# A change to a kernel

A Trainium2 kernel in raw Bass. Each change is traced through the code before it is run; then its result is given, and at the end why.

## The inputs

From the reference program:

~~~python
D_MODEL = 1024
BATCH = 1
SEQ = 256
DEPTH = 1
ML_HEADS = 4
ML_DQK = 128
ML_DV = 128
ML_W = ML_HEADS * ML_DQK
ML_CHUNK = 64
ML_CONV = 4
NSA_QH = 8
NSA_KVH = 2
NSA_DH = 64
NSA_GROUP = NSA_QH // NSA_KVH
NSA_W = NSA_QH * NSA_DH
NSA_KV_W = NSA_KVH * NSA_DH
CMP_BLOCK = 32
CMP_STRIDE = 16
CMP_HIDDEN = 256
SEL_BLOCK = 64
SEL_TOPN = 8
SEL_FORCE_BONUS = 1e4
WINDOW = 512
Q_BLOCK = 128
MEM_LEN = 256
MEM_HEADS = 4
MEM_DH = 128
MEM_W = MEM_HEADS * MEM_DH
N_EXPERTS = 32
TOP_K = 4
D_FF = D_MODEL
SWIGLU_ALPHA = 1.702
SWIGLU_LIMIT = 7.0
MOE_BLOCK = 256
N_BRANCH = 3
ROPE_THETA = 10000.0
EPS = 1e-6
NEG = -1e30
IN_SPLITS = (ML_W, ML_W, ML_HEADS * ML_DV, ML_HEADS * ML_DV, ML_HEADS, ML_HEADS,
             NSA_W, NSA_KV_W, NSA_KV_W, NSA_KV_W, NSA_KV_W, NSA_KV_W, NSA_KV_W, NSA_QH * 3,
             MEM_W, N_BRANCH * D_MODEL)
D_IN = sum(IN_SPLITS)
kernel_name = "hybrid_mlstm_nsa_memxattn_moe_block"
~~~

The reference program's inputs, by name, type and shape:

~~~text
x: float32 [1, 256, 1024]
mem: float32 [1, 256, 1024]
g_mix: float32 [1, 1024]
w_in: float32 [1, 1024, 6944]
ml_conv_w: float32 [1, 4, 1024]
ml_conv_b: float32 [1, 1024]
ml_b_i: float32 [1, 4]
ml_b_f: float32 [1, 4]
ml_g_out: float32 [1, 4, 128]
nsa_g_q: float32 [1, 64]
nsa_g_k: float32 [1, 3, 64]
cmp_pos_k: float32 [1, 32, 64]
cmp_w1_k: float32 [1, 32, 64, 256]
cmp_b1_k: float32 [1, 256]
cmp_w2_k: float32 [1, 256, 64]
cmp_pos_v: float32 [1, 32, 64]
cmp_w1_v: float32 [1, 32, 64, 256]
cmp_b1_v: float32 [1, 256]
cmp_w2_v: float32 [1, 256, 64]
g_mem: float32 [1, 1024]
w_mem_kv: float32 [1, 1024, 1024]
mem_g_q: float32 [1, 128]
mem_g_k: float32 [1, 128]
w_br_ml: float32 [1, 512, 1024]
w_br_nsa: float32 [1, 512, 1024]
w_br_mem: float32 [1, 512, 1024]
w_out: float32 [1, 1024, 1024]
g_ffn: float32 [1, 1024]
w_router: float32 [1, 1024, 32]
b_router: float32 [1, 32]
w_gu: float32 [1, 32, 1024, 2048]
b_gu: float32 [1, 32, 2048]
w_down: float32 [1, 32, 1024, 1024]
b_down: float32 [1, 32, 1024]
~~~

## The kernel

This version passes the check below. Parts that the changes do not touch are left out, as marked.

~~~python
from contextlib import ExitStack
import numpy as np
import concourse.bass as bass
from concourse import mybir
F32 = mybir.dt.float32
I32 = mybir.dt.int32
ALU = mybir.AluOpType
ACT = mybir.ActivationFunctionType
AX = mybir.AxisListType
P = 128
D = 1024
SEQ = 256
NT = SEQ // P
KT = D // P
# ... lines 15 to 18 left out
CMP_BLOCK, CMP_STRIDE, CMP_HID = 32, 16, 256
NCMP = (SEQ - CMP_BLOCK) // CMP_STRIDE + 1
CONV = 4
NE, TOPK = 32, 4
SLOT_TOK = 32
# ... lines 24 to 32 stand in the diff
UNSEL = -4096.0
WHOLE = 2.0 ** 23
C_MLQ, C_V, C_O, C_IF = 0, 1024, 1536, 2048
C_NQ, C_KCVC, C_NKV, C_NG, C_MQ, C_BR = 2056, 2568, 2824, 3336, 3360, 3872
NSLOT = 6
# ... lines 38 to 67 left out
        if h % 2 == 1:
            jobs += [f"nv{h // 2}"]
    jobs += [f"pn{x}" for x in four]
    jobs += ["wo00", "wo01", "wo10"]
    return jobs
# ... lines 73 to 79 stand in the diff
        BANK[name] = n % NB
# ... lines 81 to 87 stand in the diff
assert len(BANK) == len(JOBS)
def const_table():
    parts, at = {}, 0
    cols = []
    def add(name, a):
        nonlocal at
        full = np.zeros((P, a.shape[1]), np.float32)
        full[:a.shape[0]] = a
        parts[name] = (at, a.shape[1])
        at += a.shape[1]
        cols.append(full)
    p = np.arange(P)
    add("iota", np.tile(np.arange(ITEMS, dtype=np.float32), (P, 1)))
    add("pack", np.tile(np.float32(NE) ** np.arange(2, dtype=np.float32), (P, 1)))
    n = np.arange(NE)
    later = [m > PAD_AT for m in range(NE + 1)]
    add("later", np.tile(np.array(later[:NE] + later[1:], np.float32), (P, 1)))
    add("seat", np.tile(np.array(SEATS, np.float32), (P, 1)))
# ... lines 106 to 112 stand in the diff
    add("sum32", np.tile(np.eye(32, dtype=np.float32), (4, 1)))
    causal = np.where(p[None, :] > p[:, None], np.float32(NEG), np.float32(0)).astype(np.float32)
    add("mask256", np.concatenate([np.zeros((P, P), np.float32), causal], 1))
    add("upper", (p[:, None] <= p[None, :]).astype(np.float32))
    ends = np.arange(NCMP) * CMP_STRIDE + CMP_BLOCK - 1
    ok = np.stack([ends[None, :] <= (p + P * i)[:, None] for i in range(NT)], 1)
    add("cmp01", ok.astype(np.float32).reshape(P, -1))
    add("cmpadd", np.where(ok, np.float32(0), np.float32(NEG)).astype(np.float32).reshape(P, -1))
    add("sum4", np.tile(np.eye(32, dtype=np.float32), (4, 1)))
    half = DH // 2
    inv = np.power(10000.0, (-np.arange(half, dtype=np.float32) / np.float32(half)).astype(np.float64))
    inv = inv.astype(np.float32)
    def rope(pos):
        ang = (pos.astype(np.float32)[:, None] * inv[None, :]).astype(np.float64)
        return np.cos(ang).astype(np.float32), np.sin(ang).astype(np.float32)
# ... lines 128 to 131 left out
    c, s = rope(np.tile(ends, KVH))
    add("cosc", c)
    add("sinc", s)
    add("mhalf", np.full((P, 8), -0.5, np.float32))
    add("ident", np.eye(P, dtype=np.float32))
    add("slots", np.tile(np.arange(SLOT_TOK, dtype=np.float32), (P, 2)))
    add("ones", np.ones((P, P), np.float32))
    return np.concatenate(cols, 1), parts
# ... lines 140 to 147 left out
def hybrid_layer(nc, A, const, out):
    with ExitStack() as ctx:
        def sb(name, *shape, dt=F32):
            return ctx.enter_context(nc.sbuf_tensor(name, list(shape), dt))
        sems = {}
        def S(name):
            if name not in sems:
                sems[name] = ctx.enter_context(nc.semaphore(name))
            return sems[name]
        pieces = [("sp_", 3712), (None, 512), ("uT", 2048), ("ring", NSLOT * SLOT), ("qk", 2048), ("vo", 2056),
                  ("cp", 8 * (SEQ + 3)), ("nqr", 1024), ("nkv", NT * 512), ("bg1", 2048), ("bg0", 2048), ("x_sb", 2048), ("mT", 2048),
# ... lines 159 to 161 left out
        assert spare >= 0
        pieces += [(None, spare), ("cst", CONST.shape[1] - LATE), ("gcol", KT)]
        mem = sb("mem", P, sum(n for _, n in pieces))
        where, a = {}, 0
        for name, n in pieces:
            where[name] = mem[:, a:a + n]
            a += n
        sp_, qk, vo, mT, cp, nqr, bg0, bg1 = [where[x] for x in ("sp_", "qk", "vo", "mT", "cp", "nqr", "bg0", "bg1")]
        kcv, vcol, bcg, cst, gcol = [where[x] for x in ("kcv", "vcol", "bcg", "cst", "gcol")]
        st = sb("st", P, 160)
        qk = qk.rearrange("p (j t) -> p j t", j=8)
        ring = where["ring"].rearrange("p (s n) -> p s n", n=SLOT)
        slots_at = [LOOP_SP + SLOT * (n + 1) for n in range(10)] + [LOOP_SP, SLOT_LAST]
        slot = [mem[:, a:a + SLOT] for a in slots_at]
        uT = where["uT"].rearrange("p (k t) -> p k t", k=KT)
        x_sb = where["x_sb"].rearrange("p (i d) -> p i d", i=NT)
        nkv = where["nkv"].rearrange("p (i n) -> p i n", i=NT)
        gsb = where["gsb"].rearrange("p (i n) -> p i n", i=NT)
        wr = where["wr"].rearrange("p (k n) -> p k n", k=KT)
        bif = where["bif"][0:4, :]
        late = sp_[:, 192:192 + LATE]
        route = sp_[:, 1232:2176]
        sc = sb("sc", P, 2048)
# ... lines 185 to 191 stand in the diff
        w_full = [S(f"w_full{i}") for i in range(NSLOTS)]
        def C(name):
            a, n = CPART[name]
            return late[:, a:a + n] if a < LATE else cst[:, a - LATE:a - LATE + n]
        def bank(job):
            return banks[BANK[job]]
        def arrived(eng, job):
            eng.wait_ge(bank_full[BANK[job]], TURN[job] + 1)
        def read(ins, job):
            return ins.then_inc(bank_free[BANK[job]], 1)
        def was_read(eng, job):
            eng.wait_ge(bank_free[BANK[job]], TURN[job] + 1)
        def mid(ap, n):
            return ap.unsqueeze(1).to_broadcast([ap.shape[0], n, ap.shape[1]])
        def last(ap, n):
            return ap.unsqueeze(2).to_broadcast([ap.shape[0], ap.shape[1], n])
        ident = C("ident")
        ones = C("ones")
# ... lines 210 to 216 left out
        x1T = [a.rearrange("p (k t) -> p k t", t=SEQ) for a in (mq[:, 0:512], sp_[:, 640:1152], sc[:, 1024:2048])]
# ... lines 218 to 248 left out
        gws = sp_[:, 1312:1312 + SEQ]
# ... lines 250 to 260 left out
        assert 192 + LATE + NE <= 640
# ... lines 262 to 264 left out
        xgT, xg_next = [sp_[:, 384 + 512 * n:896 + 512 * n].rearrange("p (c n) -> p c n", c=KT) for n in range(2)]
# ... lines 266 to 270 left out
        brow_in = (S("brow_even"), S("brow_odd"))
        lg = route[:, 0:64].rearrange("p (i e) -> p i e", i=NT)
        top = route[:, 64:80].rearrange("p (i e) -> p i e", i=NT)
        sel = route[:, 80:144].rearrange("p (i e) -> p i e", i=NT)
# ... lines 275 to 280 left out
        nit = route[0:32, 276:277]
# ... lines 282 to 285 left out
        cntc = route[0:32, 416:416 + SEQ // SLOT_TOK - 1]
        over = route[0:32, 456:456 + NE]
# ... lines 288 to 295 left out
        first, end = ends[:, 0:1], ends[:, 1:2]
        before = route[0:1, 752:752 + NE]
        nlast = route[0:1, 786:787]
# ... lines 299 to 302 left out
        BG, BX, BH = banks[4], banks[5], [banks[6], banks[7]]
# ... lines 304 to 306 left out
        w_gu, b_gu, w_dn = A["w_gu"][0], A["b_gu"][0], A["w_down"][0]
# ... lines 308 to 330 left out
        def _(sp):
# ... lines 332 to 352 left out
            for n, (name, _) in enumerate(CHUNKS):
# ... lines 354 to 373 left out
                if n == 1:
# ... lines 375 to 378 left out
                    sp.dma_start(gcol, A["g_ffn"][0].rearrange("(p c) -> p c", c=KT)).then_inc(S("gcol_in"), 16)
# ... lines 380 to 400 left out
            for e in range(2):
                sp.dma_start(strips(brow[e]), b_gu[e:e + 1, :].rearrange("o (s n) -> (o s) n", s=4)).then_inc(brow_in[e], 16)
# ... lines 403 to 409 left out
                arrived(sp, f"wo{q - 3}1")
                load_chunk(sp, 0, q, False)
            arrived(sp, "lT")
            load_chunk(sp, 1, 5, True)
# ... lines 414 to 429 stand in the diff
                        for h, sem in ((0, w_full[SLOT_ODD_LAST]), (1, S("last_half"))):
                            o = SLOT // 2 * h
                            src = w_dn[ahead].rearrange("(p r) n -> p (r n)", p=P)[:, SLOT + o:SLOT + o + SLOT // 2]
# ... lines 433 to 444 stand in the diff
            sp.wait_ge(S("out_done"), 16 * 2 * NT)
        @block.gpsimd
        def _(pool):
            powers = [0]
            def power(ap, half="mhalf"):
                powers[0] += 1
                pool.wait_ge(S("mean_ready"), powers[0])
                nc.gpsimd.tensor_tensor(ap, ap, C(half)[0:ap.shape[0], 0:ap.shape[1]], ALU.pow).then_inc(S("rstd_done"), 1)
# ... lines 453 to 470 left out
        def _(pe):
            at = [0]
            def begin(job):
                assert JOBS[at[0]] == job, (job, JOBS[at[0]])
                at[0] += 1
                if TURN[job] >= 1:
                    pe.wait_ge(bank_free[BANK[job]], TURN[job])
                return banks[BANK[job]]
            def done(mm, job):
                mm.then_inc(bank_full[BANK[job]], 1)
# ... lines 481 to 484 left out
            def transposes(job, parts):
                b = begin(job)
                for o, a in parts:
                    mm = nc.tensor.transpose(b[0:a.shape[1], o:o + a.shape[0]], a, ident[0:a.shape[0], 0:a.shape[0]])
                done(mm, job)
            def tiles(a):
                return [a[:, k, :] for k in range(KT)]
            def natural(jobs, w, n, src=tiles(uT), kt=KT, c0=0):
                for i, job in jobs:
                    b = begin(job)
# ... lines 495 to 497 left out
                    done(mm, job)
# ... lines 499 to 512 left out
            both = [begin("mk0"), begin("mk1")]
            def mk_part(n, i):
# ... lines 515 to 518 left out
                if n == 3:
                    done(mm, f"mk{i}")
# ... lines 521 to 528 left out
            b = begin("vec2T")
            done(nc.tensor.transpose(b[:, 0:VROWS], vec, ident[0:VROWS, 0:VROWS]), "vec2T")
# ... lines 531 to 788 left out
            for hh in range(2):
                for j in range(2):
                    job = f"pn{hh}{j}"
                    b = begin(job)
# ... lines 793 to 798 left out
                    done(mm, job)
            mg = tiles(mergedT)
            def wo(hh, i):
                w = slot3(f"wo{hh}", KT, 512)
                b = begin(f"wo{hh}{i}")
# ... lines 804 to 806 left out
                done(mm, f"wo{hh}{i}")
# ... lines 808 to 819 left out
            b = begin("lT")
            for k in range(KT):
# ... lines 822 to 825 left out
                mm = nc.tensor.matmul(b[32 * g:32 * g + 32, 0:SEQ], wr[:, k, :], a, start=k < 4, stop=k >= 4)
            done(mm, "lT")
            was_read(pe, "lT")
            pe.wait_ge(S("late_in"), 32)
            b = begin("lg")
            for i in range(NT):
                mm = nc.tensor.matmul(b[:, NE * i:NE * i + NE], lTs[:, P * i:P * i + P], C("sum32"), start=True, stop=True)
            done(mm, "lg")
# ... lines 834 to 840 left out
            def bias(n, row):
                for s in range(4):
                    p = 32 * s
                    mm = nc.tensor.matmul(BH[n][p:p + 32, :], ones[p:p + 1, 0:32], brow[row][p:p + 1, :],
                                          start=False, stop=False, skip_group_check=True)
                mm.then_inc(S("brow_used"), 1)
            def trunk_turns(n_slot):
                return TRUNK_TURNS[n_slot] if n_slot < NSLOT else 0
            def landed(q, e, odd):
                n_slot = slot_no(q, odd)
                pe.wait_ge(w_full[n_slot], e * 8 + (8 if odd else 16 * (trunk_turns(n_slot) + 1)))
                return slot[n_slot]
            def up(q, e, n, odd):
                w = landed(q, e, odd).rearrange("p (c n) -> p c n", c=2)
                for c in range(2):
                    k = 2 * q + c
                    if k == 5:
                        pe.wait_ge(brow_in[odd], e * 8 + (8 if odd else 16))
                    for s in range(4):
                        mm = nc.tensor.matmul(BH[n][32 * s:32 * s + 32, :], xgT[:, k, 32 * n:32 * n + 32],
                                              w[:, c, 512 * s:512 * s + 512], start=k == 0, stop=k == KT - 1,
                                              skip_group_check=True)
                mm.then_inc(S("gu_done"), 1)
# ... lines 864 to 874 left out
                keep_x1(i, hh)
            pe.wait_ge(S("sel_ready"), 1)
            b = begin("rank")
            nc.tensor.matmul(b[:, 0:NE], C("strict"), sel[:, 0, :], start=True, stop=True)
# ... lines 879 to 909 stand in the diff
            pe.wait_ge(S("wts_ready"), 1)
# ... lines 911 to 918 stand in the diff
            for i in range(NT):
                o = ITEMS * i
                nc.tensor.matmul(b[:, o:o + ITEMS], rTs[:, P * i:P * i + P], Eit, start=True, stop=False)
# ... lines 922 to 930 stand in the diff
            def item_weights():
                b = begin("itw")
                for i in range(NT):
                    mm = nc.tensor.matmul(b[:, ITEMS * i:ITEMS * i + ITEMS], wTs[0:NE, P * i:P * i + P], Eit,
                                          start=True, stop=True)
                done(mm, "itw")
                assert at[0] == len(JOBS)
            def gather(j):
                pe.wait_ge(S("G_ready"), j + 1)
                for c in range(KT):
                    mm = gather_part(BX, c, 64 * c, Gm.rearrange("p i g n -> p i (g n)"))
                mm.then_inc(S("g_full"), 1)
# ... lines 943 to 948 left out
            def last_down():
                down(0, NE - 1, 1)
                w = landed(5, NE - 1, 1).rearrange("p (r n) -> p r n", r=4)
                for r in range(4):
# ... lines 953 to 955 left out
                    for hh in range(2):
                        mm = nc.tensor.matmul(BG[64 * hh + 32 * two:64 * hh + 32 * two + 32, :], actT[:, o:o + 32],
# ... lines 958 to 979 left out
            def down(d, e, odd):
                w = landed(4 + d, e, odd).rearrange("p (r n) -> p r n", r=4)
                for r in range(4):
                    o, two = 32 * (4 * d + r), r % 2
                    for hh in range(2):
                        mm = nc.tensor.matmul(BG[64 * hh + 32 * two:64 * hh + 32 * two + 32, :], actT[:, o:o + 32],
# ... lines 986 to 988 left out
            def both_down(e, odd):
                for d in range(2):
                    down(d, e, odd)
# ... lines 992 to 996 left out
            def pair(j, first=False):
                pack = pe.value_load(idx[0:1, bass.ds(j + AT_PACK, 1)], min_val=0, max_val=NE ** 3 - 1)
                left, right, before = pack & 31, (pack >> 5) & 31, pack >> 10
                i = j * 2
                def two_up(e, n):
                    def work(odd):
                        up(0, e, n, odd)
                        up(1, e, n, odd)
                    either(e, work)
                def third_up(e, n):
                    def work(odd):
                        up(2, e, n, odd)
                        bias(n, odd)
                    either(e, work)
                if not first:
                    pe.wait_ge(S("x_live"), j * 2 + 1)
                    two_up(left, 0)
                    pe.wait_ge(S("act_turned"), i)
                    pe.wait_ge(S("y_evac"), i - 1)
                    either(before, lambda odd: down(0, before, odd))
                    pe.wait_ge(S("x_live"), j * 2 + 2)
# ... lines 1018 to 1045 stand in the diff
            pe.wait_ge(S("y_evac"), last_pair * 2 + 1)
            pe.wait_ge(S("st_evac"), last_pair + 1)
            left_scatter()
            pe.wait_ge(S("act_turned"), last_pair * 2 + 2)
            last_down()
            warm(BH[0], 1, x2[:, 0, 0:128])
            right_scatter(last_pair + 1)
        @block.scalar
        def _(act):
# ... lines 1055 to 1075 left out
            for i in range(NT):
                job, r = f"mk{i}", st[:, 8 + i:9 + i]
                arrived(act, job)
                nc.scalar.activation(mkv[:, i, 0:512], bank(job)[:, :], ACT.Copy, scale=r)
                read(nc.scalar.activation(sqA[:, i, :], bank(job)[:, :], ACT.Square, scale=r), job)
            for i in range(NT):
                job = f"mv{i}"
                arrived(act, job)
                read(nc.scalar.activation(mkv[:, i, 512:1024], bank(job)[:, :], ACT.Copy, scale=st[:, 8 + i:9 + i]), job)
# ... lines 1085 to 1088 left out
            for n in range(4):
                copy(f"qk{n}", pre[:, 2 * n:2 * n + 2, 3:3 + SEQ],
# ... lines 1091 to 1095 left out
            copy("gw", gws, bank("gw")[:, 0:SEQ])
# ... lines 1097 to 1103 left out
            nc.scalar.activation(r_B, r_B, ACT.Exp, scale=-1.0).then_inc(S("act_rows"), 1)
            act.wait_ge(S("act_rows"), 1)
            nc.scalar.activation(r_B, r_B, ACT.Ln, bias=1.0).then_inc(S("act_rows"), 1)
            def mem_exp(h):
# ... lines 1108 to 1110 left out
                for i in range(NT):
                    ins = nc.scalar.activation(Pm[h % 2][:, i, :], bank(f"ms{h}")[:, 256 * i:256 * i + 256], ACT.Exp,
                                               bias=st[:, 32 + 2 * h + i:33 + 2 * h + i],
# ... lines 1114 to 1142 left out
            def ml_exp(h):
                was_read(act, f"MB{h}")
                nc.scalar.activation(Dt, Dt, ACT.Exp, scale=-1.0).then_inc(S("ml_exp"), 1)
# ... lines 1146 to 1180 left out
            for n, job in enumerate(("hkT", "hvT")):
                arrived(act, job)
                for f in range(2):
                    s = bank(job)[:, 32 * f:32 * f + 30]
                    col = vcol[:, 56 + 2 * n + f:57 + 2 * n + f]
                    nc.scalar.activation(hid[:, n, f, :], s, ACT.Identity, bias=col)
                    ins = nc.scalar.activation(hsg[:, n, f, :], s, ACT.Sigmoid, bias=col)
# ... lines 1188 to 1195 left out
            def nsa_exp(h):
# ... lines 1197 to 1200 left out
                for a, n, c in segs:
                    ins = nc.scalar.activation(s[:, a:a + n], s[:, a:a + n], ACT.Exp, bias=st[:, o + c:o + c + 1],
# ... lines 1203 to 1226 left out
            nc.scalar.activation(st[0:1, 124:125], st[0:1, 64:65], ACT.Exp, scale=0.0)
            def keep_normed(i):
                act.wait_ge(S("rstd_done"), 17 + i)
                nc.scalar.activation(x2[:, i, :].rearrange("p (c d) -> p d c", c=KT), x_sb[:, i, :].rearrange("p (d c) -> p d c", c=KT),
                                     ACT.Copy, scale=st[:, 12 + i:13 + i]).then_inc(S("x2_ready"), 1)
            for i in range(NT):
# ... lines 1233 to 1236 left out
                if i == 1:
                    copy("lT", lTs, bank("lT")[:, 0:SEQ])
                keep_normed(i)
            act.wait_ge(S("top_ready"), 1)
            nc.scalar.activation(st[:, 120:122], top[:, :, 0], ACT.Copy, scale=-1.0).then_inc(S("lg_nmax"), 1)
            act.wait_ge(S("lg_nmax"), 1)
            act.wait_ge(S("cmp_ready"), 1)
            for i in range(NT):
                ins = nc.scalar.activation(lg[:, i, :], lg[:, i, :], ACT.Exp, bias=st[:, 120 + i:121 + i])
            ins.then_inc(S("lg_exp"), 1)
            arrived(act, "rT")
            nc.scalar.activation(rTs, bank("rT")[0:NE, 0:256], ACT.Copy).then_inc(S("ranks_turned"), 1)
            copy("rT", wTs, bank("rT")[:, 256:512])
            def gates(i):
                act.wait_ge(S("g_clip"), i + 1)
                nc.scalar.activation(sg, gt, ACT.Sigmoid, scale=ALPHA).then_inc(S("g_sig"), 1)
            def results(i, n, last=False):
                act.wait_ge(S("down_done"), i * 2 + 2)
                ins = nc.scalar.activation(y_sb[64 * n:64 * n + 64, 0:512], BG[0:64, :], ACT.Copy)
                if not last:
                    ins = nc.scalar.activation(y_sb[64 * n:64 * n + 64, 512:1024], BG[64:P, :], ACT.Copy)
# ... lines 1258 to 1261 left out
            def pair(j, first=False):
                if not first:
                    results(j * 2 - 1, 1)
                gates(j * 2)
                results(j * 2, 0)
# ... lines 1267 to 1273 stand in the diff
            act.wait_ge(S("left_scattered"), 1)
            nc.scalar.activation(STs[0:64, :], STs[64:P, :], ACT.Copy).then_inc(S("weights_low"), 1)
            results(last_pair * 2 + 1, 1, last=True)
            for i in range(NT):
# ... lines 1278 to 1282 left out
        def _(dve):
            V = nc.vector
            counts = {}
            def step(ins, name="dve"):
                counts[name] = counts.get(name, 0) + 1
                ins.then_inc(S(name), 1)
                dve.wait_ge(S(name), counts[name])
            def step_read(ins, job):
                read(ins, job)
                was_read(dve, job)
# ... lines 1293 to 1296 left out
            step(V.memset(rank_it[:, :, ITEMS:], UNSEL))
            step(V.memset(vaug[:, :, :, P:P + 1], 1.0), "ones_col")
            def turned_in(name, dst, g0):
                for i in range(NT):
                    for h in range(2):
                        job = f"{name}{i}{h}"
                        arrived(dve, job)
                        read(V.tensor_tensor(dst[:, 4 * h:4 * h + 4, P * i:P * i + P],
                                             bank(job)[:, :].rearrange("p (k t) -> p k t", k=4),
                                             last(vcol[:, g0 + 4 * h:g0 + 4 * h + 4], P), ALU.mult), job)
            arrived(dve, "vecT")
            step_read(V.tensor_copy(vcol[:, 0:8], bank("vecT")[:, 0:8]), "vecT")
# ... lines 1309 to 1317 left out
            step_read(V.tensor_copy(vcol[:, 8:8 + VROWS], bank("vec2T")[:, 0:VROWS]), "vec2T")
# ... lines 1319 to 1325 left out
            def head_norm(x, ss, g, hd, sq, nh):
                step(V.tensor_reduce(ss, sq, AX.X, ALU.add))
                rstd(ss, ss, hd)
                step(V.tensor_tensor(x, x, last(ss, hd), ALU.mult))
# ... lines 1330 to 1337 left out
            for n in range(2):
                for j in range(4 * n, 4 * n + 4):
                    was_read(dve, f"qk{j // 2}")
                    step(V.tensor_scalar(qk[:, j, :], pre[:, j, 0:SEQ], vcol[:, 16 + j:17 + j], vcol[:, 48 + j:49 + j],
                                         ALU.mult, ALU.add))
                    for a in range(1, CONV):
                        col = vcol[:, 16 + 8 * a + j:17 + 8 * a + j]
                        ins = V.scalar_tensor_tensor(out=qk[:, j, :], in0=pre[:, j, a:a + SEQ], scalar=col, in1=qk[:, j, :],
# ... lines 1346 to 1358 left out
            step_read(V.scalar_tensor_tensor(out=r_g, in0=bank("gif")[0:4, 0:256], scalar=bif[:, 0:1], in1=r_B,
# ... lines 1360 to 1384 left out
            def rope(dst, src, cos, sin, nh):
# ... lines 1386 to 1392 left out
                for d in dst:
                    ins = V.tensor_tensor(d[:, :, 0:32], a, b, ALU.subtract)
# ... lines 1395 to 1397 left out
                for d in dst:
                    ins = V.tensor_tensor(d[:, :, 32:64], a, b, ALU.add)
# ... lines 1400 to 1431 left out
            for i in range(NT):
                ins = V.tensor_tensor(hml[:, i], num[:, :, i, 0:P], last(st[:, 152 + 4 * i:156 + 4 * i], P), ALU.mult)
# ... lines 1434 to 1481 left out
            def nsa_mask(h):
# ... lines 1483 to 1489 left out
                step_read(V.tensor_tensor(s1, bank(f"sA{h}")[:, :].rearrange("p (b m) -> p b m", b=2),
                                          mid(C("mask256"), 2), ALU.add), f"sA{h}")
                arrived(dve, f"sB{h}")
                V.tensor_tensor(s0, bank(f"sB{h}")[:, 0:256].rearrange("p (b m) -> p b m", b=2),
                                mid(C("mask256")[:, P:256], 2), ALU.add)
                step_read(V.tensor_tensor(sc_, bank(f"sB{h}")[:, 256:286], C("cmpadd"), ALU.add), f"sB{h}")
                V.tensor_reduce(st[:, o + 4:o + 6], s1, AX.X, ALU.max)
                V.tensor_reduce(st[:, o + 1:o + 3], s0, AX.X, ALU.max)
                step(V.tensor_reduce(st[:, o:o + 6].rearrange("p (i b) -> p i b", i=2)[:, :, 0],
                                     sc_.rearrange("p (i n) -> p i n", i=2), AX.X, ALU.max))
                step(V.tensor_scalar(st[:, o:o + 6], st[:, o:o + 6], -1.0, None, ALU.mult), "nsa_nmax")
            def nsa_weights(h):
# ... lines 1502 to 1504 left out
                step(V.tensor_tensor(sc_, sc_, C("cmp01"), ALU.mult))
                c3 = st[:, o:o + 6].rearrange("p (i b) -> p i b", i=2)
                step(V.tensor_reduce(c3[:, :, 0], sc_.rearrange("p (i n) -> p i n", i=2), AX.X, ALU.add))
# ... lines 1508 to 1513 left out
                V.tensor_tensor(s1, s1, last(st[:, o + 4:o + 6], 256), ALU.mult)
                V.tensor_tensor(s0, s0, last(st[:, o + 1:o + 3], P), ALU.mult)
# ... lines 1516 to 1535 left out
            def x1_part(hh, i):
# ... lines 1537 to 1539 left out
                step_read(V.tensor_tensor(xs, xs, bank(job)[:, :], ALU.add), job)
            for hh, i in ((0, 0), (0, 1), (1, 0)):
                x1_part(hh, i)
            for h in range(2):
# ... lines 1544 to 1547 left out
                for i in range(NT):
                    job = f"xT{i}{h}"
                    arrived(dve, job)
                    for dst, k, n in ((x1T[0], 0, 2), (x1T[1], 2, 2)) if h == 0 else ((x1T[2], 4, 4),):
                        ins = V.tensor_tensor(dst[:, :, P * i:P * i + P],
                                              bank(job)[:, P * (k % 4):P * (k % 4 + n)].rearrange("p (k t) -> p k t", k=n),
                                              last(vcol[:, 92 + k:92 + k + n], P), ALU.mult)
# ... lines 1555 to 1558 left out
            arrived(dve, "lg")
            for i in range(NT):
                ins = V.scalar_tensor_tensor(out=lg[:, i, :], in0=bank("lg")[:, NE * i:NE * i + NE], scalar=st[:, 12 + i:13 + i],
                                             in1=b_r, op0=ALU.mult, op1=ALU.add)
            step_read(ins, "lg")
            for i in range(NT):
                ins = V.max(top[:, i, :], lg[:, i, :])
            step(ins, "top_ready")
            for i in range(NT):
                V.tensor_scalar(sel[:, i, :], lg[:, i, :], top[:, i, TOPK - 1:TOPK], None, ALU.is_gt)
                ins = V.tensor_scalar(eqv[:, i, :], lg[:, i, :], top[:, i, TOPK - 1:TOPK], None, ALU.is_equal)
            step(ins, "cmp_ready")
            step(V.tensor_reduce(ngt, sel, AX.X, ALU.add))
            for i in range(NT):
                ins = V.tensor_tensor_scan(cum[:, i, :], ones[:, 0:NE], eqv[:, i, :], ngt[:, i:i + 1], ALU.mult, ALU.add)
            step(ins)
            for i in range(NT):
                ins = V.scalar_tensor_tensor(out=cum[:, i, :], in0=cum[:, i, :], scalar=float(TOPK), in1=eqv[:, i, :],
                                             op0=ALU.is_le, op1=ALU.mult)
            step(ins)
            step(V.tensor_tensor(sel, sel, cum, ALU.add), "sel_ready")
            dve.wait_ge(S("lg_exp"), 1)
            wts = w_it[:, :, 0:NE]
# ... lines 1582 to 1588 stand in the diff
            for i in range(NT):
                V.scalar_tensor_tensor(out=Gm[:, i, 0, :], in0=C("slots")[:, 0:SLOT_TOK], scalar=bank("rank")[:, NE * i:NE * i + 1],
                                       in1=sel[:, i, 0:1].to_broadcast([P, SLOT_TOK]), op0=ALU.is_equal, op1=ALU.mult
# ... lines 1592 to 1618 stand in the diff
            step(V.tensor_scalar(whole, total, 0.5, WHOLE, ALU.mult, ALU.add))
            step(V.scalar_tensor_tensor(out=pad, in0=whole, scalar=-WHOLE, in1=half, op0=ALU.add, op1=ALU.not_equal))
            V.scalar_tensor_tensor(out=pairs, in0=pad, scalar=0.5, in1=half, op0=ALU.mult, op1=ALU.add)
            step(V.scalar_tensor_tensor(out=starts, in0=C("later")[0:NE, :], scalar=pad, in1=bank("first")[0:NE, 0:2 * NE],
                                        op0=ALU.min, op1=ALU.add))
            step_read(V.scalar_tensor_tensor(out=before[:, 0:NE - 1], in0=starts[0:1, 0:NE - 1], scalar=float(NE),
                                             in1=bank("first")[0:1, 97:96 + NE], op0=ALU.mult, op1=ALU.add), "first")
            step(V.tensor_copy(idx[0:1, 0:NE - 1], before[:, 0:NE - 1]), "order_ready")
            V.tensor_scalar(nlast, pairs[0:1, :], -1.0, None, ALU.add)
            step(V.tensor_tensor(picked, starts.rearrange("p (a n) -> p a n", a=2), mid(Hs, 2), ALU.mult))
            step(V.tensor_reduce(ends, picked, AX.X, ALU.add))
            k = C("iota")[0:NE, 0:ITEMS]
# ... lines 1631 to 1637 stand in the diff
            step(V.tensor_copy(rank_it[:, :, 0:ITEMS], bank("it")[:, 0:2 * ITEMS].rearrange("p (i k) -> p i k", i=2)))
            def of_pair(table, j, n):
                return table[:, :, bass.ds(j * 2, 2)].unsqueeze(3).to_broadcast([P, NT, 2, n])
            def slots(n):
                return C("slots")[:, 0:n].unsqueeze(1).unsqueeze(1).to_broadcast([P, NT, 2, n])
# ... lines 1643 to 1649 left out
            seat_row = bank("it")[0:1, 2 * ITEMS:3 * ITEMS].rearrange("p (j g) -> p j g", g=2)
            step(V.tensor_tensor(packs, seat_row, mid(C("pack")[0:1, :], PAIRS), ALU.mult))
            step(V.tensor_reduce(packed, packs, AX.X, ALU.add))
            step_read(V.scalar_tensor_tensor(out=packed[:, 1:], in0=seat_row[:, 0:PAIRS - 1, 1], scalar=float(NE * NE),
                                             in1=packed[:, 1:], op0=ALU.mult, op1=ALU.add), "it")
            step(V.tensor_copy(idx[0:1, AT_PACK:AT_PACK + PAIRS], packed), "idx_ready")
            def go_live(half):
                V.tensor_copy(xgT[:, 4 * half:4 * half + 4, :], xg_next[:, 4 * half:4 * half + 4, :]).then_inc(S("x_live"), 1)
            def activate(i, n, live=False):
                dve.wait_ge(S("gu_done"), i * 4 + 4)
                h = BH[n][:, :].rearrange("p (f two) -> p f two", two=2)
                g, u = gt, ut
                V.tensor_scalar(g, h[:, :, 0], LIMIT, None, ALU.min).then_inc(S("g_clip"), 1)
                V.tensor_scalar(u, h[:, :, 1], -LIMIT, LIMIT, ALU.max, ALU.min).then_inc(S("u_clip"), 1)
                if live:
                    go_live(1)
                dve.wait_ge(S("g_sig"), i + 1)
                V.tensor_tensor(g, g, sg, ALU.mult).then_inc(S("gs_done"), 1)
                dve.wait_ge(S("u_clip"), i + 1)
                dve.wait_ge(S("gs_done"), i + 1)
                V.scalar_tensor_tensor(out=ar.rearrange("p (r f) -> p f r", r=8), in0=u.rearrange("p (f r) -> p f r", r=8), scalar=1.0,
                                       in1=g.rearrange("p (f r) -> p f r", r=8), op0=ALU.add, op1=ALU.mult).then_inc(S("act_ready"), 1)
# ... lines 1672 to 1679 stand in the diff
                if not final:
                    onehot(j + 2)
                weighted(j)
                if not final:
                    dve.wait_ge(S("g_evac"), j + 1)
# ... lines 1685 to 1691 stand in the diff
            V.tensor_tensor(xgT[:, :, 32:64], BX[:, :].rearrange("p (c n) -> p c n", c=KT)[:, :, 32:64], last(gcol, 32),
                            ALU.mult).then_inc(S("x_right"), 1)
            onehot(1)
            pair(0, first=True)
            with dve.Fori(1, last_pair) as j:
                pair(j)
            pair(last_pair, final=True)
            dve.wait_ge(S("down_done"), last_pair * 4 + 4)
            V.tensor_copy(y_sb[0:64, 512:1024], BG[64:P, :]).then_inc(S("last_y"), 1)
# ... lines 1701 to 1703 left out
_INS = ["x", "mem", "g_mix", "w_in", "ml_conv_w", "ml_conv_b", "ml_b_i", "ml_b_f", "ml_g_out", "nsa_g_q", "nsa_g_k",
        "cmp_pos_k", "cmp_w1_k", "cmp_b1_k", "cmp_w2_k", "cmp_pos_v", "cmp_w1_v", "cmp_b1_v", "cmp_w2_v", "g_mem",
        "w_mem_kv", "mem_g_q", "mem_g_k", "w_br_ml", "w_br_nsa", "w_br_mem", "w_out", "g_ffn", "w_router", "b_router",
        "w_gu", "b_gu", "w_down", "b_down"]
def kernel(**inputs):
# ... lines 1709 to 1712 left out
    for name in _INS:
        a = np.ascontiguousarray(inputs[name])
        arrays[f"in_{name}"] = a
        A[name] = nc.dram_tensor(f"in_{name}", a.shape, mybir.dt.from_np(a.dtype), kind="ExternalInput").ap()
    arrays["shape_consts"] = CONST
    const = nc.dram_tensor("shape_consts", CONST.shape, F32, kind="ExternalInput").ap()
    out = nc.dram_tensor("out", (1, SEQ, D), F32, kind="ExternalOutput").ap()
# ... lines 1720 to 1722 left out
~~~

## The check

Each version is built for the chip and then run in the instruction-level simulator with its race detector on. The run must end, and the outputs must be finite and agree with the reference within bounds. A version can fail by a data race, a semaphore race, a deadlock, NaN or inf, wrong values, a read of memory that it has not written, or a refusal by the build. The simulator fills memory that was never written with NaN and refuses most reads of bytes that still belong to an earlier tile.

## Change 1, to the kernel above

~~~diff
--- before.py
+++ after.py
@@ -24,9 +24,10 @@
 ITEMS = NE + SEQ * TOPK // SLOT_TOK
 PAIRS = ITEMS // 2
 PAD_AT = 27
-SEATS = [0, 1, 16, 8, 24, 12, 20, 28, 4, 22, 26, 6, 30, 10, 18, 14, 2, 3, 27, 5, 11, 19, 13, 21, 29, 23, 7, 25, 9, 15, 17, 31]
-assert sorted(SEATS) == list(range(NE))
-AT_PACK, AT_LAST = NE, NE + PAIRS
+PINNED = 3
+SEATS = [0, 1, 2, 16, 8, 24, 12, 20, 28, 4, 22, 26, 6, 30, 10, 18, 14, 3, 27, 5, 11, 19, 13, 21, 29, 23, 7, 25, 9, 15, 17, 31]
+assert sorted(SEATS) == list(range(NE)) and SEATS[:PINNED] == list(range(PINNED))
+AT_PACK, AT_LAST, AT_TURN = NE, NE + PAIRS, NE + PAIRS + 1
 EPS = 1e-6
 NEG = -1e30
 LIMIT, ALPHA = 7.0, 1.702
@@ -73,7 +74,7 @@
 JOBS = job_order()
 NB = 8
 X1 = ["xT00", "xT10", "wo11", "xT01", "xT11"]
-TAIL = ["lT", "lg", "rank", "count", "first", "rT", "it", "itw"]
+TAIL = ["lT", "lg", "rank", "items", "count", "first", "rT", "it", "itw"]
 BANK, TURN = {}, {}
 for n, name in enumerate(JOBS + X1 + TAIL):
     if n < len(JOBS):
@@ -81,7 +82,7 @@
     elif name == "wo11":
         BANK[name] = 0
     else:
-        BANK[name] = {"xT00": 5, "xT10": 6, "xT01": 7, "xT11": 4, "lT": 5, "lg": 6, "rank": 5, "count": 7,
+        BANK[name] = {"xT00": 5, "xT10": 6, "xT01": 7, "xT11": 4, "lT": 5, "lg": 6, "rank": 5, "items": 5, "count": 7,
                       "first": 7, "rT": 7, "it": 5, "itw": 4}[name]
     TURN[name] = sum(BANK[other] == BANK[name] for other in list(BANK)[:-1])
 JOBS += X1 + TAIL
@@ -106,7 +107,7 @@
     add("seen", (p[:, None] - NE).astype(np.float32))
     add("nhalf", np.full((P, 1), -0.5, np.float32))
     add("full", np.tile(np.arange(SLOT_TOK, SEQ, SLOT_TOK, dtype=np.float32), (P, 1)))
-    key = (NE - 1 - n + np.where(n == 0, 1 << 20, 0) + np.where(n == 1, 1 << 19, 0)).astype(np.float32)
+    key = (NE - 1 - n + np.where(n < PINNED, 1 << (20 - np.minimum(n, PINNED)), 0)).astype(np.float32)
     add("key", np.tile(key, (P, 1)))
     add("strict", (p[:, None] < p[None, :]).astype(np.float32))
     add("scale", np.full((P, NE), float(NE), np.float32))
@@ -185,7 +186,7 @@
         mq = sb("mq", P, 2048)
         rank_it = sb("rank_it", P, NT, ITEMS + 2)
         w_it = sb("w_it", P, NT, ITEMS)
-        idx = sb("idx", 1, AT_LAST + 1, dt=I32)
+        idx = sb("idx", 1, AT_TURN + 1, dt=I32)
         banks = [ctx.enter_context(nc.psum_tensor(f"bank{i}", [P, 512], F32)) for i in range(NB)]
         bank_full = [S(f"bank_full{i}") for i in range(NB)]
         bank_free = [S(f"bank_free{i}") for i in range(NB)]
@@ -414,16 +415,15 @@
             sp.wait_ge(S("x1_kept"), 1)
             sp.wait_ge(S("x2_ready"), 2)
             load_chunk(sp, 1, 3, True)
-            def load_round(n, odd, final=False):
-                turn = sp.value_load(idx[0:1, bass.ds(n, 1)], min_val=0, max_val=NE * ITEMS - 1)
-                f, ahead = sp.snap(sp.to_reg(turn >> 5)), sp.snap(sp.to_reg(turn & 31))
+            def load_round(f, ahead, odd, final=False):
                 for q in range(4):
                     sp.wait_ge(S("gu_done"), f * 4 + (q + 1))
                     load_chunk(sp, ahead, q, not odd)
                     if q == 2:
                         sp.wait_ge(S("brow_used"), f + 1)
                         sp.dma_start(strips(brow[not odd]),
-                                     b_gu[bass.ds(ahead, 1), :].rearrange("o (s n) -> (o s) n", s=4)).then_inc(brow_in[not odd], 16)
+                                     (b_gu[ahead:ahead + 1, :] if final is None else b_gu[bass.ds(ahead, 1), :]
+                                      ).rearrange("o (s n) -> (o s) n", s=4)).then_inc(brow_in[not odd], 16)
                 for q in (4, 5):
                     sp.wait_ge(S("down_done"), f * 2 + (q - 3))
                     if q == 5 and final:
@@ -433,12 +433,16 @@
                             sp.dma_start(slot[SLOT_ODD_LAST][:, o:o + SLOT // 2], src).then_inc(sem, 16)
                     else:
                         load_chunk(sp, ahead, q, not odd)
+            def ordered_round(n, odd, final=False):
+                turn = sp.value_load(idx[0:1, bass.ds(n, 1)], min_val=0, max_val=NE * ITEMS - 1)
+                load_round(sp.snap(sp.to_reg(turn >> 5)), sp.snap(sp.to_reg(turn & 31)), odd, final)
+            sp.wait_ge(S("first_turn"), 1)
+            load_round(sp.value_load(idx[0:1, AT_TURN:], min_val=0, max_val=SEQ // SLOT_TOK - 1), PINNED - 1, True, final=None)
             sp.wait_ge(S("order_ready"), 1)
             with sp.Fori(0, NE // 2 - 2) as r:
-                load_round(r * 2 + 1, True)
-                load_round(r * 2 + 2, False)
-            load_round(NE - 3, True)
-            load_round(NE - 2, False, final=True)
+                ordered_round(r * 2 + 2, False)
+                ordered_round(r * 2 + 3, True)
+            ordered_round(NE - 2, False, final=True)
             for i in range(NT):
                 sp.wait_ge(S("left_out"), i + 1)
                 sp.dma_start(out_t[:, i, 0:512], x2[:, i, 0:512]).then_inc(S("out_done"), 16)
@@ -879,31 +883,34 @@
             nc.tensor.matmul(b[:, NE:2 * NE], ones, sel[:, 0, :], start=True, stop=False)
             done(nc.tensor.matmul(b[:, NE:2 * NE], C("strict"), sel[:, 1, :], start=False, stop=True), "rank")
             keep_x1(1, 1).then_inc(S("x1_kept"), 1)
-            b = begin("count")
-            key, scale = C("key")[0:1, :], C("scale")
-            for i in range(NT):
-                nc.tensor.matmul(b[0:NE, 0:NE], scale, sel[:, i, :], start=i == 0, stop=False)
-            nc.tensor.matmul(b[0:NE, 0:NE], ones[0:1, 0:NE], key, start=False, stop=True)
-            for i in range(NT):
-                nc.tensor.matmul(b[0:NE, 32:33], sel[:, i, :], scale[:, 0:1], start=i == 0, stop=False)
-            nc.tensor.matmul(b[0:NE, 32:33], key, ones[0:1, 0:1], start=False, stop=True)
-            for i in range(NT):
-                mm = nc.tensor.matmul(b[0:NE, 33:34], sel[:, i, :], ones[:, 0:1], start=i == 0, stop=i == NT - 1)
-            done(mm, "count")
-            pe.wait_ge(S("x2_ready"), 2)
-            pe.wait_ge(S("G_left"), 2)
             def left_gather(h):
                 for c in range(4 * h, 4 * h + 4):
                     mm = gather_part(BG, c, 32 * c, Gm[:, :, 0, :])
                 mm.then_inc(S("left_full"), 1)
+            pe.wait_ge(S("x2_ready"), 2)
+            pe.wait_ge(S("G_left"), 2)
             left_gather(0)
+            b = begin("items")
+            for i in range(NT):
+                mm = nc.tensor.matmul(b[0:NE, 0:1], sel[:, i, :], ones[:, 0:1], start=i == 0, stop=i == NT - 1)
+            done(mm, "items")
+            b = begin("count")
+            key, scale = C("key")[0:1, :], C("scale")
+            for i in range(NT):
+                nc.tensor.matmul(b[0:NE, 0:NE], scale, sel[:, i, :], start=i == 0, stop=False)
+            nc.tensor.matmul(b[0:NE, 0:NE], ones[0:1, 0:NE], key, start=False, stop=True)
+            for i in range(NT):
+                nc.tensor.matmul(b[0:NE, 32:33], sel[:, i, :], scale[:, 0:1], start=i == 0, stop=False)
+            done(nc.tensor.matmul(b[0:NE, 32:33], key, ones[0:1, 0:1], start=False, stop=True), "count")
+            was_read(pe, "lg")
+            pe.wait_ge(S("x_live"), 1)
+            up(0, 0, 0, 0)
+            up(1, 0, 0, 0)
             pe.wait_ge(S("seats_ready"), 1)
             b = begin("first")
             nc.tensor.matmul(b[0:1, 96:96 + NE], C("seen")[0:NE, :], Hs, start=True, stop=True)
             done(nc.tensor.matmul(b[0:NE, 0:2 * NE + 1], nit.to_broadcast([NE, NE]), AA, start=True, stop=True), "first")
-            was_read(pe, "lg")
-            pe.wait_ge(S("x_live"), 1)
-            up(0, 0, 0, 0)
+            left_gather(1)
             b = begin("rT")
             for i in range(NT):
                 nc.tensor.transpose(b[0:NE, P * i:P * i + P], rank_it[:, i, 0:NE], ident)
@@ -911,8 +918,9 @@
             for g in range(4):
                 nc.tensor.matmul(b[32 * g:32 * g + 32, 256:384], w_it[:, g // 2, 0:NE], ident, start=True, stop=True)
             done(nc.tensor.matmul(b[0:NE, 384:512], w_it[:, 1, 0:NE], ident, start=True, stop=True), "rT")
-            left_gather(1)
-            up(1, 0, 0, 0)
+            pe.wait_ge(S("x_live"), 2)
+            up(2, 0, 0, 0)
+            bias(0, 0)
             pe.wait_ge(S("ranks_turned"), 1)
             pe.wait_ge(S("items_ready"), 1)
             b = begin("it")
@@ -922,9 +930,7 @@
                 nc.tensor.matmul(b[:, o:o + ITEMS], ones[0:NE, :], Ait, start=False, stop=True)
             mm = nc.tensor.matmul(b[0:1, 2 * ITEMS:3 * ITEMS], seat, Eit, start=True, stop=True)
             done(mm, "it")
-            pe.wait_ge(S("x_live"), 2)
-            up(2, 0, 0, 0)
-            bias(0, 0)
+            up(3, 0, 0, 0)
             was_read(pe, "rT")
             pe.wait_ge(S("bdn_in"), 16 * 4)
             add_b_down()
@@ -1018,28 +1024,28 @@
                     third_up(left, 0)
                     either(before, lambda odd: down(1, before, odd))
                     either(left, lambda odd: up(3, left, 0, odd))
-                if first:
-                    pe.wait_ge(S("x_right"), 1)
-                else:
+                if not first:
                     pe.wait_ge(S("st_evac"), j)
-                gather(j + 1)
-                if not first:
+                    gather(j + 1)
                     pe.wait_ge(S("y_evac"), i)
                     scatter()
                 pe.wait_ge(S("act_turned"), i + 1)
                 either(left, lambda odd: both_down(left, odd))
+                if first:
+                    pe.wait_ge(S("x_right"), 1)
                 two_up(right, 1)
+                if first:
+                    gather(j + 1)
                 pe.wait_ge(S("g_evac"), j + 1)
                 turn_weights(j)
                 third_up(right, 1)
                 either(right, lambda odd: up(3, right, 1, odd))
             item_weights()
-            up(3, 0, 0, 0)
             was_read(pe, "it")
             gather(0)
             was_read(pe, "itw")
             pe.wait_ge(S("idx_ready"), 1)
-            last_pair = pe.value_load(idx[0:1, AT_LAST:], min_val=NE // 2 - 1, max_val=PAIRS - 1)
+            last_pair = pe.value_load(idx[0:1, AT_LAST:AT_LAST + 1], min_val=NE // 2 - 1, max_val=PAIRS - 1)
             pair(0, first=True)
             with pe.Fori(1, last_pair + 1) as j:
                 pair(j)
@@ -1267,7 +1273,7 @@
                 weights(j)
                 gates(j * 2 + 1)
             act.wait_ge(S("idx_ready"), 1)
-            last_pair = act.value_load(idx[0:1, AT_LAST:], min_val=NE // 2 - 1, max_val=PAIRS - 1)
+            last_pair = act.value_load(idx[0:1, AT_LAST:AT_LAST + 1], min_val=NE // 2 - 1, max_val=PAIRS - 1)
             pair(0, first=True)
             with act.Fori(1, last_pair + 1) as j:
                 pair(j)
@@ -1582,7 +1588,6 @@
             step(V.tensor_tensor(wts, lg, sel, ALU.mult))
             step(V.tensor_reduce(st[:, 122:124], wts, AX.X, ALU.add))
             step(V.reciprocal(st[:, 122:124], st[:, 122:124]))
-            step(V.tensor_tensor(wts, wts, last(st[:, 122:124], NE), ALU.mult), "wts_ready")
             V.memset(AA[:, 2 * NE:], 1.0)
             arrived(dve, "rank")
             rk, ranks = rank_it[:, :, 0:NE], bank("rank")[:, 0:64].rearrange("p (i e) -> p i e", i=2)
@@ -1592,27 +1597,30 @@
                                        ).then_inc(S("G_left"), 1)
             step_read(V.scalar_tensor_tensor(out=rk, in0=ranks, scalar=-UNSEL, in1=sel, op0=ALU.add, op1=ALU.mult), "rank")
             V.tensor_scalar(rk, rk, UNSEL, None, ALU.add)
+            step(V.tensor_tensor(wts, wts, last(st[:, 122:124], NE), ALU.mult), "wts_ready")
             def gathered(dst, b, g, sem):
                 n = dst.shape[2]
                 V.tensor_tensor(dst, b.rearrange("p (c n) -> p c n", n=n), last(g, n), ALU.mult).then_inc(sem, 1)
+            dve.wait_ge(S("gcol_in"), 16)
+            def left_in(h):
+                dve.wait_ge(S("left_full"), h + 1)
+                gathered(xgT[:, 4 * h:4 * h + 4, 0:32], BG[:, 128 * h:128 * h + 128], gcol[:, 4 * h:4 * h + 4], S("x_live"))
+            left_in(0)
+            arrived(dve, "items")
+            step_read(V.tensor_scalar(cntc, C("full")[0:NE, :], bank("items")[0:NE, 0:1], None, ALU.is_lt), "items")
+            step(V.tensor_reduce(nit, cntc, AX.X, ALU.add))
+            step(V.tensor_copy(idx[0:1, AT_TURN:], nit[0:1, :]), "first_turn")
+            V.tensor_scalar(nit, nit, 1.0, None, ALU.add)
             arrived(dve, "count")
             cb = bank("count")
-            V.tensor_scalar(over, cb[0:NE, 0:NE], cb[0:NE, 32:33], None, ALU.is_gt)
-            step_read(V.tensor_scalar(cntc, C("full")[0:NE, :], cb[0:NE, 33:34], None, ALU.is_lt), "count")
-            V.tensor_reduce(nit, cntc, AX.X, ALU.add)
+            step_read(V.tensor_scalar(over, cb[0:NE, 0:NE], cb[0:NE, 32:33], None, ALU.is_gt), "count")
             step(V.tensor_reduce(place, over, AX.X, ALU.add))
-            V.tensor_scalar(nit, nit, 1.0, None, ALU.add)
             n32 = C("iota")[0:NE, 0:NE]
             step(V.scalar_tensor_tensor(out=over, in0=n32, scalar=place, in1=C("seat")[0:NE, :], op0=ALU.is_equal, op1=ALU.mult))
             step(V.tensor_reduce(seat, over, AX.X, ALU.add))
             V.tensor_scalar(Hs, n32, seat, None, ALU.is_equal)
             V.tensor_scalar(AA[:, 0:NE], n32, seat, None, ALU.is_gt)
             step(V.tensor_scalar(AA[:, NE:2 * NE], n32, seat, None, ALU.is_ge), "seats_ready")
-            dve.wait_ge(S("gcol_in"), 16)
-            def left_in(h):
-                dve.wait_ge(S("left_full"), h + 1)
-                gathered(xgT[:, 4 * h:4 * h + 4, 0:32], BG[:, 128 * h:128 * h + 128], gcol[:, 4 * h:4 * h + 4], S("x_live"))
-            left_in(0)
             arrived(dve, "first")
             total = bank("first")[0:NE, 2 * NE:2 * NE + 1]
             V.tensor_scalar(half, total, 0.5, None, ALU.mult)
@@ -1631,7 +1639,7 @@
             step(V.tensor_scalar(Eit, k, first, None, ALU.is_ge))
             V.tensor_scalar(Ait, k, first, -float(SLOT_TOK), ALU.subtract, ALU.mult)
             step(V.scalar_tensor_tensor(out=Eit, in0=k, scalar=end, in1=Eit, op0=ALU.is_lt, op1=ALU.mult))
-            V.tensor_copy(idx[0:1, AT_LAST:], nlast)
+            V.tensor_copy(idx[0:1, AT_LAST:AT_LAST + 1], nlast)
             step(V.tensor_tensor(Ait, Ait, Eit, ALU.mult), "items_ready")
             left_in(1)
             arrived(dve, "it")
@@ -1672,8 +1680,8 @@
                 dve.wait_ge(S("act_ready"), i + 1)
                 V.transpose(actT, ar).then_inc(S("act_turned"), 1)
             def pair(j, first=False, final=False):
-                activate(j * 2, 0)
                 if not first:
+                    activate(j * 2, 0)
                     dve.wait_ge(S("st_full"), j)
                 dve.wait_ge(S("g_full"), j + 2)
                 gathered(xg_next, BX[:, :], gcol, S("g_evac"))
@@ -1685,7 +1693,8 @@
                     dve.wait_ge(S("gu_done"), j * 8 + 6)
                     go_live(0)
                 activate(j * 2 + 1, 1, live=not final)
-            last_pair = dve.value_load(idx[0:1, AT_LAST:], min_val=NE // 2 - 1, max_val=PAIRS - 1)
+            last_pair = dve.value_load(idx[0:1, AT_LAST:AT_LAST + 1], min_val=NE // 2 - 1, max_val=PAIRS - 1)
+            activate(0, 0)
             arrived(dve, "itw")
             step_read(V.tensor_copy(w_it[:, :, :], bank("itw")[:, 0:2 * ITEMS].rearrange("p (i k) -> p i k", i=2)), "itw")
             dve.wait_ge(S("g_full"), 1)
~~~

### Trace

1. The hunks in order.
   - Constants: `PINNED = 3`; `SEATS` pins 0, 1, 2; `AT_TURN = NE + PAIRS + 1`; `idx` grows by one int32.
   - `TAIL` gains `"items"` between `rank` and `count`, on bank 5.
   - `key`: bonus for experts 0, 1, 2.
   - sp: `load_round(f, ahead, odd, final)`; a first round from `idx[AT_TURN]` behind `first_turn`, then `ordered_round`.
   - pe: `left_gather(0)`, then `items`, `count`, `up(0)`, `up(1)`, `first`, `left_gather(1)`, `rT`, `up(2)`, bias, `it`, `up(3)`; in `pair(first)` the gather moves behind `two_up(right, 1)`.
   - act: `AT_LAST:AT_LAST + 1`.
   - dve: `wts` normalisation later, `left_in(0)` earlier, `items` read, `first_turn`; `activate(0, 0)` hoisted before `itw` is read.

2. Seats and key. The new list is 0, 1, 2, 16, 8, 24, 12, 20, 28, 4, 22, 26, 6, 30, 10, 18, 14, 3, 27, 5, 11, 19, 13, 21, 29, 23, 7, 25, 9, 15, 17, 31: 32 entries, a permutation, so the assert holds. Bonuses are 1<<20, 1<<19, 1<<18 for n = 0, 1, 2. `scale` times a count is at most 32*256 = 8192, so the bonuses dominate and places 0, 1, 2 go to experts 0, 1, 2. The largest value, about 1.06 million, is exact in fp32. For n ≥ 3, `np.minimum` keeps the shift at 17 and `np.where` selects 0. Seats 0, 1, 2 therefore hold experts 0, 1, 2.

3. Do ITEMS and PAIRS bounds survive? ITEMS = 32 + 32 = 64 and PAIRS = 32. AT_PACK = 32, AT_LAST = 64, AT_TURN = 65; `idx` has 66 columns. `idx[0:1, AT_TURN:]` is one element, and every old `AT_LAST:` use is now `AT_LAST:AT_LAST + 1`. The packed write covers 32..63. Closed.

4. Bank turns. Tail jobs on bank 5: xT00, lT, rank, items, it. The turn is counted in BANK insertion order, which puts items after rank and before it. PE begins in the order lT, lg, rank, items, count, first, rT, it, itw, matching `JOBS`. `begin("items")` waits until `rank` is read. DVE: `step_read(... "rank")` comes before `left_in(0)` and before `arrived(dve, "items")`. The earlier bank-5 read by `Gm` sits on the same DVE queue ahead of the counted rank read. `begin("it")` waits on the items read, which `step_read` supplies. Each job has one `then_inc`. Closed.

5. Is there a PE/DVE cycle near the front? PE after rank waits `x2_ready` ≥ 2 and `G_left` ≥ 2. `G_left` comes from DVE after `arrived("rank")`, before the rank read's wait. `left_gather(0)` writes BG = bank 4. DVE reads rank, finishes `wts`, waits `gcol_in`, then `left_full` ≥ 1, and reads BG. PE meanwhile does items (bank 5), count (bank 7), then waits lg read and `x_live` ≥ 1, which `left_in(0)` supplies. `x2_ready` comes from ACT's `keep_normed`, independent of these. `gcol_in` is issued in SP's chunk loop, well before. No cycle here.

6. Does `rT` use of bank 7 conflict? Bank 7 order is count, first, rT. `begin("first")` waits for count's single read, now the `over` instruction, the only reader. `over` reads two PSUM operands from one tensor, one a pointer scalar, as before. Then `up(0)` and `up(1)` write BH[0] = bank 6, whose lg job was read (`was_read(pe, "lg")`). Waiting for `w_full` of chunks 0 and 1 of expert 0 concerns preloaded weights. `up(1)` formerly stood after `left_gather(1)`; it uses k = 2, 3, within the first half of `xgT` (chunks 0–3), which `x_live` ≥ 1 covers.

7. `left_gather(1)` writes BG columns 128..255 while DVE reads BG columns 0..127 in `left_in(0)`: same bank. `up(0)` is behind `x_live` ≥ 1, incremented by `left_in(0)`'s read, and `left_gather(1)` follows on PE. Ordered. `left_in(1)` is after `items_ready` and waits `left_full` ≥ 2, then `x_live` = 2.

8. `up(2)` and `bias` now precede `it` and wait `x_live` ≥ 2. DVE reaches `left_in(1)` after `first` arrives and after `order_ready` and `items_ready`, none of which needs rT, `up(2)` or `it`. PE issues `first`, `left_gather(1)`, `rT`, then waits `x_live` 2. `begin("rT")` waits for the `first` read, done by DVE. rT needs `wts_ready`, now set early. `rank_it` is written by `V.tensor_scalar(rk, rk, UNSEL...)` without a step, but the following `step(... "wts_ready")` is later on the same queue; PE waits `wts_ready`, an in-order completion after that op. The semaphore wait of the step covers the engine's earlier instruction as the passing code used it for `seats_ready`. Closed as far as completion follows the strict FIFO of VectorE.

9. Does the moved `wts` read its inputs safely? `st[:, 122:124]` is stepped at reciprocal. Closed. `rk` is read after a step by the in-place second operation. Closed.

10. `first_turn`: `cntc` reads `bank("items")[0:NE, 0:1]` as pointer scalar, steps, then `nit` reduces `cntc` and steps, then copies `nit[0:1]` to idx and steps. `seats` are not yet known, but row 0 is expert 0 on partition 0. `nit[0]` is the number of extra items, without the +1. The later `nit + 1` is written after the copy's step, so the read is finished. The `nit` write is unstepped, and is next read by PE behind `seats_ready`, several DVE steps later. Is `AT_TURN` right? The round that loads ahead = 2 replaces expert 0's slots, and needs f = the last item of expert 0. Expert 0's items number nit0 = 1 + extra, so its last index is extra, if no padding follows. `max_val` is 256/32 − 1 = 7, and `cntc` has 7 columns. Closed.

11. Does padding affect it? `PAD_AT = 27`, with `later` = m > 27, shifts only seats after 27. Old `load_round(n)` used idx[n]: turn>>5 = f, turn&31 = ahead. `before[n]` = starts[n+1-ish]*NE + `first[97+n]`, where the latter is Σ(p − NE)·Hs[p, seat n+1], that is expert(seat n+1) − 32. So idx[n] = starts[0, n]*32 + expert(seat n+1) − 32 = (starts − 1)*32 + expert. `starts[0, 0:NE]` is on row 0, column n, meaning items before or through seat n; `AA[:, 0:NE]` is n32 > seat, giving starts of seat n, so entry n has f = start(n) − 1, the last item of seat n − 1, and ahead = expert at seat n + 1. Entry 1: f = nit(0) − 1 = extra, ahead = seat 2. That equals the new first round with ahead = PINNED − 1 = 2. It agrees.

12. Parity. The old sequence was round 1 (odd True), round 2 (False), ... NE − 3 = 29 (True), NE − 2 = 30 (False, final). New: first round odd True; loop r = 0..13 does 2r+2 False, 2r+3 True: 2..29; then 30 False final. All 30 rounds keep parity. `final=None` is falsy, so q = 5 uses `load_chunk`, with `ahead` the Python int 2 and `b_gu[2:3]`. `load_chunk(sp, ahead, q, False)` is already called with plain ints such as `load_chunk(sp, 1, 5, True)`, so an int expert is legal.

13. `f` in the first round is the raw result of `value_load`, used in `f * 4 + (q + 1)`. The other path uses `sp.snap(sp.to_reg(...))`, but PE and ACT use `value_load` results directly in `last_pair * 2 + 1`. Closed. The first-round sp loads may now start before `order_ready`: they wait `gu_done` ≥ f*4 + 1.

14. `gu_done` with f = 0: q = 0 waits 1, the chunk of `up(0)`. Is the slot being replaced only used there? With f = 0, expert 0 has one item, so `up(0, 0)` is its only use. If extra = 1, f = 1 waits 5, the right item of pair 0. Closed. `brow_used` ≥ f + 1: bias precedes `up(3)`. At q = 3 the wait is `gu_done` f*4 + 4.

15. `gu_done` to DVE: `activate(0, 0)` waits `gu_done` ≥ 4, where `up(3)` now comes before `itw`. DVE reaches it after `idx_ready`. `up(3)` is issued after `it` with no wait except weights and `x_live`. ACT must deliver `g_sig` ≥ 1 through `gates(0)` in `pair(0)`, after ACT's wait on `idx_ready`. ACT needs nothing from `itw` there. `activate` then increments `act_turned`.

16. PE after `up(3)`: `was_read("rT")`, bdn, `add_b_down()` into left-out lines, `item_weights`, `was_read("it")`, `gather(0)`, `was_read("itw")`. 
   DVE's `activate(0, 0)` needs only `gu_done` 4 and ACT, so `itw` is read afterwards. In `pair(0)`, `gather(1)` waits `G_ready` 2 from `onehot(1)`, issued behind `x_right`, and DVE waits `g_full` 2 afterwards. BX was read before `x_right`. No cycle. Whether `gt`, `ut` or `ar` share bytes with `wTs` or `Eit`, which `itw` still reads, rests on left-out lines.

17. Back to step 5: which bytes does the earlier `left_in(0)` write? `xgT` is `sp_[:, 384:896]` as 8 chunks of 64. `xgT[:, 0:4, 0:32]` is `sp_` columns 384–415, 448–479, 512–543 and 576–607. Late constants live at `sp_[:, 192:192 + LATE]`, and `assert 192 + LATE + NE <= 640` allows them to reach past 384.

18. Offsets from the printed `add` calls: iota 0–63, pack 64–65, later 66–129, seat 130–161, seen 162, nhalf 163, full 164–170, key 171–202, strict 203–330, scale 331–362, sum32 363–394, mask256 from 395. `LATE` itself is left out. The assert bounds it to 416, and PE's `wait_ge(S("late_in"), 32)` directly before its first use of `C("sum32")` indicates that sum32 is late; everything before it is then late too. In `sp_`: key 363–394, strict 395–522, scale 523–554, sum32 555–586. `b_r` would then fit in 587–618, consistent with the assert.

19. Overlap: `left_in(0)` writes 384–394, the last 11 columns of key, and 523–543, the first 21 columns of scale. It also overwrites strict and sum32, whose matmuls are finished: `arrived("rank")` and `arrived("lg")` precede on DVE. Key and scale are read by the `count` matmuls, among them `nc.tensor.matmul(b[0:NE, 0:NE], scale, sel[:, i, :], ...)` and the two `key` matmuls.

20. Is count ordered before the write? DVE waits `left_full` ≥ 1, incremented by the last matmul of `left_gather(0)`. PE issues items and count after that matmul. `arrived(dve, "count")` comes after `left_in(0)`, as does `arrived(dve, "items")`. PE's wait on `x_live` ≥ 1 comes after count. So neither direction has a wait. The old order put `left_in(0)` after `seats_ready`, hence after `arrived(dve, "count")`, which protected these bytes. The Trainium skill states that the engines run in parallel and are ordered only through semaphores, so the pair is unordered.

21. Remaining places: seat (322–353), full (356–362) and iota (192–255) lie below 384 and survive for DVE's later reads. `left_in(1)` writes 640 and up, above the late area.

22. Weighing: the unordered overlap of `left_in(0)` with the `count` operands stands on every schedule. If the write wins, key and scale hold activations and the ranking is wrong, but the race detector should report first. The one inference is `LATE`, supported by the wait and the assert. The forecast is a data race in SBUF.

Verdict before the run: it fails with a data race (chance of passing: 8 in 100).

### Result

The version failed with a data race.

~~~text
RaceCondition: Single-core race (core 0)
WRITE(mem) without proper synchronization with prior op READ(mem) which is PE instruction #902, but this WRITE is only synchronized with PE instructions through #898.
Prior Instruction I-1783 :  PE Matmult out=[dt.float32@bank7_set:[[512, 32], [1, 32]]] in=[dt.float32@mem_set+1344:[[51656, 128], [1, 32]], dt.float32@mem_set+523:[[51656, 128], [1, 32]]] start_tensor_calc=False stop_tensor_calc=False tile_size=(128, 32) tile_position=(0, 0) 
Current Instruction I-3856 : DVE TensorTensor wait:S[left_full]>=1 out=[dt.float32@mem_set+384:[[51656, 128], [64, 4], [1, 32]]] in=[dt.float32@bank4_set:[[512, 128], [1, 128]], dt.float32@mem_set+51648:[[51656, 128], [1, 4], [0, 32]]] op=AluOpType.mult  update:S[x_live]++1
~~~

## Trying a fix

Steps 19 and 20 found this: DVE I-3856, `left_in(0)`, writes `mem` from +384 in four blocks, over +523, the `scale` operand of the `count` matmul I-1783. `left_full` covers PE only through #898. The write must wait for `count`, whose completion DVE awaits later anyway.

~~~diff
--- before.py
+++ after.py
@@ -1606,5 +1606,4 @@
                 dve.wait_ge(S("left_full"), h + 1)
                 gathered(xgT[:, 4 * h:4 * h + 4, 0:32], BG[:, 128 * h:128 * h + 128], gcol[:, 4 * h:4 * h + 4], S("x_live"))
-            left_in(0)
             arrived(dve, "items")
             step_read(V.tensor_scalar(cntc, C("full")[0:NE, :], bank("items")[0:NE, 0:1], None, ALU.is_lt), "items")
@@ -1613,4 +1612,5 @@
             V.tensor_scalar(nit, nit, 1.0, None, ALU.add)
             arrived(dve, "count")
+            left_in(0)
             cb = bank("count")
             step_read(V.tensor_scalar(over, cb[0:NE, 0:NE], cb[0:NE, 32:33], None, ALU.is_gt), "count")
~~~

The last `count` matmul signals completion before the write, so both `key` and `scale` are finished with. PE reaches `count` without needing `x_live`, so the new order closes no cycle, and all counts stay. The early `items` read and `first_turn` remain. The open risk is the hoisted `activate(0, 0)`: its scratch tiles may share bytes with operands of `item_weights`, placed in left-out lines, a fault the first race could have hidden. Chance of passing: 77 in 100.

The patched version passed the check.

The run confirms that `left_in(0)` may follow `arrived(dve, "count")`; a chip did not run the patched version. The patch cures the fault. It gives up the overlap of that evacuation with `items` and `count`, so `x_live` comes after both, though still before the seats are worked out. Issuing `count` before `left_gather(0)` on PE is another place to mend. The forecast's shared scratch tiles were a guess at left-out lines; no such race was reported.

## Why change 1 failed

The rule comes from the code and is confirmed by the message: a compute instruction's SBUF overwrite must be ordered after another engine's last read of the bytes it covers. Before the change, `left_in(0)` stood after `seats_ready` and so after `arrived(dve, "count")`, which protected `key` and `scale`.

The Trainium skill's architecture page calls unsynchronised access a real hazard, so on a chip the unpatched version may rank experts from overwritten operands; how often is not known.

The trace in hindsight. The forecast was right, by the reported cause. Steps 17 to 20 decided it, and they hold.

Three statements are false. Step 11 first gives `before[n]` as `starts[n+1-ish]*NE` plus a term; the code reads `starts[0:1, 0:NE - 1]`, so the index is n, as the same step then uses, and its conclusion holds. Step 4, "Tail jobs on bank 5: xT00, lT, rank, items, it": `xT00` stands in `X1`, not `TAIL`; the bank and turn argument is unaffected. Step 8 says that `wts_ready` is "now set early" and covers the `rank_it` write. The change sets it later than before, and PE's `pe.wait_ge(S("wts_ready"), 1)` stands after the `rank_it` transposes of `rT`. What orders those transposes is PE's earlier waits on `x_live` and `seats_ready`, which DVE increments after that write, so the conclusion holds.

Step 18 inferred `LATE`, whose definition is left out; the address in the message settles that `scale` is late. Step 6 assumed preloaded weights, and step 16 left possible sharing of `gt`, `ut` or `ar` open on left-out lines. The patched version resolves those only as far as the simulator's check goes.

To carry over. When a change moves a write ahead of a wait that used to precede it, list every constant or buffer that shares the written columns, by offset, and find the wait that orders each remaining read before the write.
